# A change to a kernel

A Trainium2 kernel in raw Bass. Each change is traced through the code before it is run; then its result is given, and at the end why.

## The inputs

From the reference program:

~~~python
D_MODEL = 1024
BATCH = 1
SEQ = 256
DEPTH = 2
N_A_LAYERS = DEPTH // 2
N_B_LAYERS = DEPTH - N_A_LAYERS
MLSTM_HEADS = 4
MLSTM_INNER = 2 * D_MODEL
MLSTM_HEAD_DIM = MLSTM_INNER // MLSTM_HEADS
CONV_WIDTH = 4
MLSTM_CHUNK = 128
ATTN_HEADS = 16
ATTN_HEAD_DIM = D_MODEL // ATTN_HEADS
MOBA_BLOCK = 256
MOBA_TOPK = 3
MOBA_QCHUNK = 32
N_EXPERTS = 16
N_GROUPS = 4
EXPERTS_PER_GROUP = N_EXPERTS // N_GROUPS
MOE_TOPK = 2
D_FF_EXPERT = 512
MOE_ROW_BLOCK = 256
DEEPNORM_ALPHA = (2.0 * DEPTH) ** 0.25
DEEPNORM_BETA = (8.0 * DEPTH) ** -0.25
LN_EPS = 1e-5
N_MOD_PER_LAYER = 6
D_FF = 2816
FFN_RESID = 0.5
EPS = 1e-6
GM_WIDTH = 512
GM_GROUPS = 4
GM_GROUP_DIM = GM_WIDTH // GM_GROUPS
GM_CHUNK = 128
MLA_HEADS = 8
MLA_Q_RANK = 384
MLA_KV_RANK = 256
MLA_NOPE = 64
MLA_ROPE = 32
MLA_QK_DIM = MLA_NOPE + MLA_ROPE
MLA_V = 64
MLA_WIDTH = MLA_HEADS * MLA_V
ROPE_THETA = 10000.0
Q_BLOCK = 128
SSD_HEADS = 8
SSD_HEAD_DIM = 64
SSD_INNER = SSD_HEADS * SSD_HEAD_DIM
SSD_GROUPS = 2
def setup_inputs(seed=0):
    out = dict(first_inputs(seed))
    for name, value in second_inputs(seed + 1).items():
        if name != "x":
            out[name + "_2"] = value
    return out
def setup_inputs(seed=0):
    import zlib
    import numpy as np
    out = dict(_drawn_inputs(seed))
    spreads = {}
    factors = {'a_gn_g': 8.0,
     'a_skip': 8.0,
     'gm_v_norm_2': 7.39,
     'mla_q_norm_2': 8.0,
     'mla_kv_norm_2': 5.56,
     'mla_q_gain_2': 8.0,
     'mla_k_gain_2': 8.0,
     'ssd_conv_b_2': 3.019}
    for name, (base, spread) in spreads.items():
        noise = np.random.default_rng([zlib.crc32(name.encode()), seed]).standard_normal(out[name].shape)
        drawn = base * np.exp(spread * noise) if base else spread * noise
        out[name] = __import__('jax').numpy.asarray(drawn.astype(out[name].dtype))
    for name, factor in factors.items():
        out[name] = (out[name] * factor).astype(out[name].dtype)
    return out
~~~

## The kernel

This version passes the check below. Parts that the changes do not touch are left out, as marked.

~~~python
from contextlib import ExitStack
import numpy as np
# ... lines 3 to 8 stand in the diff
AX = mybir.AxisListType
P = 128
T = 256
TT = T // P
D = 1024
DC = D // P
DEPTH = 2
# ... lines 16 to 20 left out
DI = 2 * D
# ... lines 22 to 27 left out
AD = D // AH
NE = 16
# ... lines 30 to 32 left out
FF = 2816
# ... lines 34 to 54 left out
WSLOTS = 4
WCOLS = DC * (512 + SH)
ADA_FIRST = 6
ADA_UNITS = (DEPTH * 6 + 2) * D // 512
ADA_IN = [[n for n in range(ADA_FIRST, ADA_UNITS) if (n - ADA_FIRST) * 8 // (ADA_UNITS - ADA_FIRST) == i]
          for i in range(8)]
HB = 128
SLOTS = 64
PAIRS = NE // 2
PAIR_UNITS = 6
PAIR_LOOP = (1, PAIRS // 2 - 1)
# ... lines 66 to 71 stand in the diff
    [("conv_b", 16), ("gn_g", 16), ("skip", 16), ("ffn1", 16), ("mix", 16), ("ffn2", 16), ("gmv", 8), ("ssdn", 8),
     ("qn", 6)],
    [("conv_w2", 64), ("conv_b2", 16)],
]
SOURCES = {"b_ada": "b_ada", "c": "c", "kvn": "mla_kv_norm_2", "ln_g": "ln_g", "ln_b": "ln_b", "conv_w": "a_conv_w",
           "conv_b": "a_conv_b", "gn_g": "a_gn_g", "skip": "a_skip", "ffn1": "ffn1_norm_2", "mix": "mix_norm_2",
           "ffn2": "ffn2_norm_2", "gmv": "gm_v_norm_2", "ssdn": "ssd_norm_2", "qn": "mla_q_norm_2",
           "conv_w2": "ssd_conv_w_2", "conv_b2": "ssd_conv_b_2"}
class Signal:
    def __init__(self, sem):
        self.sem, self.seen = sem, {}
    def upto(self, who, n=1):
        self.seen[who] = self.seen.get(who, 0) + n
        return self.seen[who]
def build(nc, A, out):
    ctx = ExitStack()
    with ctx:
        def sb(name, shape, dt=F32):
            return ctx.enter_context(nc.sbuf_tensor(name, shape, dt))
        def sem(name):
            return ctx.enter_context(nc.semaphore(name))
        wring = sb("wring", [P, WSLOTS, WCOLS])
        X = sb("X", [P, DC, T])
# ... lines 95 to 101 stand in the diff
        upper = sb("upper", [P, TT, T])
        strict = sb("strict", [P, TT, T])
        neg_st = sb("neg_st", [P, TT, T])
        neg_qk = sb("neg_qk", [P, TT, T])
        alibi = sb("alibi", [P, TT, T])
        slot_no = sb("slot_no", [P, SLOTS])
        over_flag = sb("over_flag", [1, DEPTH], I32)
        mods = sb("mods", [P, 112])
        gmw = sb("gmw", [P, DEPTH, GMG, P])
        bsb = sb("bsb", [P, DEPTH, GMG, P])
        gainb = sb("gainb", [P, 2, DEPTH, QK])
        wr = sb("wr", [P, DC, NE])
        wif = sb("wif", [P, DIC, 2 * NH])
        bif = sb("bif", [NH, 2])
        brb = sb("brb", [P, NE])
        dtb = sb("dtb", [P, DEPTH, SH])
        alb = sb("alb", [P, DEPTH, SH])
        dsk = sb("dsk", [P, DEPTH, SI // P])
        posi = sb("posi", [P, TT], I32)
        posf = sb("posf", [P, TT])
        invf = sb("invf", [P, HR])
        trig = sb("trig", [P, 2, TT, HR])
        rank4 = sb("rank4", [P, NGRP])
        rank16 = sb("rank16", [P, NE])
        eps_ln = sb("eps_ln", [P, 1])
        eps_rms = sb("eps_rms", [P, 1])
# ... lines 128 to 133 stand in the diff
            return yacc[m // 2][:, (m % 2) * T:(m % 2 + 1) * T]
        def view(off, *shape, parts=P):
            n = int(np.prod(shape))
            v = arena[0:parts, off:off + n]
            if len(shape) == 2:
                return v.rearrange("p (a b) -> p a b", a=shape[0])
            if len(shape) == 3:
                return v.rearrange("p (a b c) -> p a b c", a=shape[0], b=shape[1])
            return v
        col = {}
        for t, rows in enumerate(TABLE):
# ... lines 145 to 157 left out
        w_landed = [sem(f"w_landed{i}") for i in range(WSLOTS)]
        bank_full = [sem(f"bank_full{i}") for i in range(4)]
        bank_drained = [sem(f"bank_drained{i}") for i in range(4)]
# ... lines 161 to 167 left out
        dve_steps = sem("dve_steps")
        consts_derived = sem("consts_derived")
        c_ready = sem("c_ready")
        h_ready = Signal(sem("h_ready"))
# ... lines 172 to 188 left out
        hc_ready = Signal(sem("hc_ready"))
        hsq_ready = Signal(sem("hsq_ready"))
# ... lines 191 to 196 stand in the diff
        flagged = sem("flagged")
        scattered = sem("scattered")
        over_landed, over_filled, over_moved, over_up, over_silu, over_scaled, over_hid, over_down = (
            [sem(f"over_{what}{l}") for l in range(DEPTH)]
            for what in ("landed", "filled", "moved", "up", "silu", "scaled", "hid", "down"))
        down_done = Signal(sem("down_done"))
# ... lines 203 to 226 left out
        uses = {}
        freed = []
# ... lines 229 to 234 left out
        def drained(name):
            k = uses[name]
            return bank_drained[k % 4], k // 4 + 1
        def drain_sem(name):
            return bank_drained[uses[name] % 4]
        def pair_use(l, i, odd, step):
            steps = LAST_STEPS if isinstance(i, int) and 2 * i + odd == PAIRS - 1 else PAIR_STEPS
# ... lines 242 to 246 left out
        def pair_drained(l, i, odd, step):
            b, n = pair_use(l, i, odd, step)
            return bank_drained[b], n + 1
        def pair_bank(l, i, odd, step):
            return bank[pair_use(l, i, odd, step)[0]]
        def pair_drain_sem(l, i, odd, step):
            return bank_drained[pair_use(l, i, odd, step)[0]]
# ... lines 254 to 279 left out
        Htok = view(0, TT, D)
# ... lines 281 to 286 left out
        ye = view(5120, D)
        S_e = view(6144, T)
# ... lines 289 to 296 stand in the diff
        ka = view(2048, DC, T)
        va = view(4096, TT, D)
# ... lines 299 to 328 left out
        def _(pe):
            mm = nc.tensor.matmul
            def fill(name):
                k = len(uses)
                uses[name] = k
                if k >= 4:
                    pe.wait_ge(bank_drained[k % 4], k // 4)
                return bank[k % 4]
            def filled(name, ins):
                ins.then_inc(bank_full[uses[name] % 4], 1)
            def weights(tag):
# ... lines 340 to 342 left out
                pe.wait_ge(w_landed[u % WSLOTS], 48 * (u // WSLOTS + 1))
# ... lines 344 to 346 left out
            def product(name, w, rhs, fresh=None, part=P):
                b = fill(name)
                n = w.shape[1]
                for k in range(n):
                    if fresh is not None:
                        pe.wait_ge(fresh.sem, fresh.upto("pe"))
                    last = mm(b[0:part, 0:T], w[:, k, :], rhs[:, k, :], start=(k == 0), stop=(k == n - 1))
                filled(name, last)
            def column_sums(name, src, n, fresh=None, moved=None):
                b = fill(name)
                for k in range(n):
                    if fresh is not None:
                        pe.wait_ge(fresh.sem, fresh.upto("pe"))
# ... lines 360 to 377 left out
            def ada_unit(n):
                w = weights(f"ada{n}")[:, 0:DC * 512].rearrange("p (k n) -> p k n", k=DC)
                b = fill(f"ada{n}")
                for k in range(DC):
                    g = 32 * (k % 4)
                    last = mm(b[g:g + 32, :], cT[:, k, :], w[:, k, :], start=(k < 4), stop=(k >= DC - 4),
                              skip_group_check=True)
# ... lines 385 to 438 left out
            for h in range(NH):
# ... lines 440 to 471 left out
                for k in range(DHC):
                    mm(b[:, 0:T], km[:, k, 0:P], qm[:, k, :], start=(k == 0), stop=(k == DHC - 1))
                for k in range(DHC):
                    last = mm(b[:, T + P:2 * T], km[:, k, P:T], qm[:, k, P:T], start=(k == 0), stop=(k == DHC - 1))
# ... lines 476 to 479 left out
                mm(b[:, 0:T], ident[0:NH, h:h + 1].broadcast_to([NH, P]), lrow[5][:, :], start=True, stop=True)
                filled(f"mbc{h}", mm(b[:, T:2 * T], ident[0:NH, h:h + 1].broadcast_to([NH, P]), lrow[6][:, :], start=True, stop=True))
# ... lines 482 to 484 left out
            for n in range(D // 256):
# ... lines 486 to 491 left out
            def layer_norm(tag, y=None):
                column_sums(f"{tag}.mean", X, DC, None if y else sum_ready, y)
# ... lines 494 to 524 stand in the diff
                with pe.Fori(1, turns) as i:
                    for j in range(BODY):
                        up(i, j + 1)
                        down(i, j)
                for j in range(rest):
# ... lines 530 to 540 stand in the diff
                    for k in range(DC):
                        if i == 0:
                            pe.wait_ge(h_ready.sem, h_ready.upto("pe"))
                        last = mm(b[:, i * NE:(i + 1) * NE], H[:, k, i * P:(i + 1) * P], wr[:, k, :],
                                  start=(k == 0), stop=(k == DC - 1))
                filled(f"logits{l}", last)
                for n in range(2 * TT):
                    i, half = divmod(n, 2)
                    b = fill(f"ht{l}.{n}")
                    for c in range(4):
                        last = nc.tensor.transpose(b[:, c * P:(c + 1) * P], H[:, 4 * half + c, i * P:(i + 1) * P],
# ... lines 552 to 555 left out
                for i in range(TT):
                    for j in range(i + 1):
                        last = mm(b[:, i * NE:(i + 1) * NE], upper[:, j, i * P:(i + 1) * P], mask_t[:, j, :],
                                  start=(j == 0), stop=(j == i))
                filled(f"rank{l}", last)
            def gather(banks):
                for k in range(DC):
                    for i in range(TT):
                        last = mm(banks[k // 4][:, (k % 4) * P:(k % 4 + 1) * P], Htok[:, i, k * P:(k + 1) * P],
# ... lines 565 to 567 left out
            def moe(l):
# ... lines 569 to 577 left out
                u0, k0 = len(tags), len(uses)
                uses[f"moe{l}.g0"] = k0
                def unit(i, odd, n, k, cols):
                    u = u0 + PAIR_UNITS * odd + n
                    pe.wait_ge(w_landed[u % WSLOTS], i * (48 * 2 * PAIR_UNITS // WSLOTS) + 48 * (u // WSLOTS + 1))
                    return wring[:, u % WSLOTS, 0:k * cols].rearrange("p (k n) -> p k n", k=k)
                def take(i, odd, step):
                    b, n = pair_use(l, i, odd, step)
                    pe.wait_ge(bank_drained[b], n)
                    return bank[b]
                def done(i, odd, step, ins):
                    ins.then_inc(bank_full[pair_use(l, i, odd, step)[0]], 1)
# ... lines 590 to 595 left out
                def pair(i, odd):
                    first, last_pair = (isinstance(i, int) and 2 * i + odd == p for p in (0, PAIRS - 1))
                    for n in range(2):
                        pe.wait_ge(*(drained(names[n]) if first else pair_drained(l, i, odd - 1, f"xg{n}")))
# ... lines 600 to 621 left out
                    for step in ("S", "d0", "d1"):
                        pe.wait_ge(*pair_drained(l, i, odd, step))
# ... lines 624 to 640 left out
            def general(l, last_uses):
                for k in last_uses:
                    pe.wait_ge(bank_drained[k % 4], k // 4 + 1)
# ... lines 644 to 656 left out
                with pe.Fori(0, NE) as e:
                    pe.wait_ge(over_landed[l], e * 48 + 48)
                    for n in range(blocks):
# ... lines 660 to 665 left out
                        for m in range(DC):
                            last = mm(ysum(m), wd[:, n, m * P:(m + 1) * P], hid_o, start=False, stop=False,
                                      skip_group_check=True)
# ... lines 669 to 700 left out
            for name, src, fresh in (("k", H2, h2_ready), ("v", H2, None), ("q", H, h_ready)):
                for n in range(2):
# ... lines 703 to 712 left out
                    for m in range(4):
                        product(f"b{name}{4 * n + m}", w[:, :, m * P:(m + 1) * P], src, fresh if n + m == 0 else None)
# ... lines 715 to 733 left out
            routing(1)
            moe(1)
# ... lines 736 to 742 stand in the diff
                    return weights(t + tag)[:, 0:k * n].rearrange("p (k n) -> p k n", k=k)
                w = unit("u", DC, GMW)
                for m in range(4):
                    product(f"{t}u{m}", w[:, :, m * P:(m + 1) * P], H, h_ready if m == 0 else None)
                used_by(f"{t}u3")
                def token_major(name, i, w, src, n):
                    b = fill(name)
                    for k in range(w.shape[1]):
                        last = mm(b[:, 0:n], src[:, k, i * P:(i + 1) * P], w[:, k, :],
# ... lines 752 to 754 left out
                for i in range(TT):
                    token_major(f"{t}v{i}", i, w, H, GMW)
                used_by(f"{t}v1")
                w = unit("cq", DC, QR)
                for m in range(QR // P):
                    product(f"{t}cq{m}", w[:, :, m * P:(m + 1) * P], H)
                used_by(f"{t}cq2")
                w = unit("ckv", DC, KVR + ROPE)
                for m in range(KVR // P):
                    product(f"{t}ckv{m}", w[:, :, m * P:(m + 1) * P], H)
# ... lines 765 to 863 left out
                for n in range(NB):
                    for hf in range(2):
                        w = unit(f"g{n}.{hf}", DC, 512)
                        for m in range(4):
                            product(f"{t}g{n}.{4 * hf + m}", w[:, :, m * P:(m + 1) * P], H)
                        used_by(f"{t}g{n}.{4 * hf + 3}")
                    w = unit(f"br{n}", 4, D)
# ... lines 871 to 880 left out
                for hf in range(2):
                    w = unit(f"o{hf}", DC, 512)
                    for m in range(4):
# ... lines 884 to 890 stand in the diff
                    b = fill(f"out{i}.{hf}")
                    for m in range(4):
                        last = nc.tensor.transpose(b[:, m * P:(m + 1) * P], X[:, 4 * hf + m, i * P:(i + 1) * P], ident[:, :])
                    filled(f"out{i}.{hf}", last)
        def swiglu_turns(steps):
            return divmod(steps, BODY)
        @block.scalar
        def _(act):
            f = nc.scalar.activation
            def evac(name, dst, src=None, func=ACT.Copy, last=True, **kw):
                act.wait_ge(*full(name))
                ins = f(dst, bank_of(name)[0:dst.shape[0], 0:T] if src is None else src, func, **kw)
                if last:
                    ins.then_inc(drain_sem(name), 1)
            for t, rows in enumerate(TABLE):
                r = 0
                for name, n in rows:
                    act.dma_start(prow[r:r + n, t, :], A[SOURCES[name]].flatten().rearrange("(r p) -> r p", p=P)) \
                        .then_inc(rows_landed, 16)
                    r += n
            act.dma_start(xin, A["x"][0].rearrange("(i p) d -> p i d", p=P)).then_inc(x_landed, 16)
            with nc.allow_non_contiguous_dma(reason="small tables"):
                act.dma_start(wif[:, :, :], A["a_w_if"][0].rearrange("(k p) n -> p k n", p=P)).then_inc(small_landed, 16)
                act.dma_start(bif[:, :], A["a_b_if"].rearrange("o (g h) -> h (o g)", h=NH)).then_inc(small_landed, 16)
                act.dma_start(wr[:, :, :], A["moe_w_router"].rearrange("(k p) n -> p k n", p=P)).then_inc(small_landed, 16)
                act.dma_start(brb[:, :], A["moe_b_router"].partition_broadcast(P)).then_inc(small_landed, 16)
                act.dma_start(posi[:, :], A["positions_2"].rearrange("o (i p) -> p (o i)", p=P)).then_inc(small_landed, 16)
                act.dma_start(dtb[:, :, :], A["ssd_dt_bias_2"].partition_broadcast(P)).then_inc(small_landed, 16)
                act.dma_start(alb[:, :, :], A["ssd_a_log_2"].partition_broadcast(P)).then_inc(small_landed, 16)
                act.dma_start(gmw[:, :, :, :], A["gm_w_s_2"].rearrange("l g t s -> t l g s")).then_inc(small_landed, 16)
                act.dma_start(bsb[:, :, :, :], A["gm_b_s_2"].partition_broadcast(P)).then_inc(small_landed, 16)
                act.dma_start(gainb[:, 0, :, :], A["mla_q_gain_2"].partition_broadcast(P)).then_inc(small_landed, 16)
                act.dma_start(gainb[:, 1, :, :], A["mla_k_gain_2"].partition_broadcast(P)).then_inc(small_landed, 16)
# ... lines 924 to 930 left out
            f(cT[:, :, :], pcol[:, t, r:r + DC].unsqueeze(2).broadcast_to([P, DC, 32]), ACT.Silu).then_inc(c_ready, 1)
# ... lines 932 to 936 left out
            def conv_silu(m, dst, bias, n):
                act.wait_ge(conv_summed.sem, conv_summed.upto("act"))
                f(dst[:, m, :], dst[:, m, :], ACT.Silu, bias=vec(bias, n)).then_inc(conv_ready.sem, 1)
# ... lines 940 to 985 left out
            def squares(fresh, moved=None):
                for k in range(DC):
                    if moved is None:
                        act.wait_ge(fresh.sem, fresh.upto("act"))
# ... lines 990 to 995 left out
            def rms_norm(tag, moved=None):
                squares(x_ready, moved)
                evac(f"{tag}.ms", nrm[:, 0, :], func=ACT.Sqrt, scale=1.0 / D, bias=eps_rms[:, :])
# ... lines 999 to 1004 left out
            def moe(l):
                for n in range(2):
                    evac(f"xg{l}.{n}", XG[:, 4 * n:4 * n + 4, :].rearrange("p k s -> p (k s)"), bank_of(f"xg{l}.{n}")[:, :])
                def move(i, odd, step, dst, func=ACT.Copy):
                    act.wait_ge(*pair_full(l, i, odd, step))
                    f(dst, pair_bank(l, i, odd, step)[:, :], func).then_inc(pair_drain_sem(l, i, odd, step), 1)
                def pair(i, odd):
                    move(i, odd, "g", sge, ACT.Silu)
                    if not (isinstance(i, int) and 2 * i + odd == PAIRS - 1):
# ... lines 1014 to 1016 left out
                    move(i, odd, "d1", ye[:, 512:D])
# ... lines 1018 to 1020 left out
                with act.If(flag > 0):
                    act.wait_ge(over_filled[l], 1)
                    f(gT, bank[0][0:NE, 0:T], ACT.Copy).then_inc(over_moved[l], 1)
                    for e in range(0, NE, 2):
                        act.wait_ge(over_filled[l], e // 2 + 2)
                        f(gbc[:, e:e + 2, :].rearrange("p a t -> p (a t)"), bank[0][:, :], ACT.Copy) \
                            .then_inc(over_moved[l], 1)
                    with act.Fori(0, NE) as e:
# ... lines 1029 to 1046 stand in the diff
                    S, E, c = Ss[h % 2], Es[h % 2], 64 + 8 * (h % 2)
                    f(E[:, 0, 0:P], S[:, 0, 0:P], ACT.Exp, bias=sm[:, c:c + 1], accum_out=sm[:, c + 2:c + 3])
                    f(E[:, 1, :], S[:, 1, :], ACT.Exp, bias=sm[:, c + 1:c + 2], accum_out=sm[:, c + 3:c + 4]) \
# ... lines 1050 to 1078 left out
            routing(1)
            moe(1)
# ... lines 1081 to 1087 stand in the diff
                    evac(f"{t}u{m}", us[:, m, :], func=ACT.Gelu)
                for i in range(TT):
# ... lines 1090 to 1102 left out
                for m in range(4):
                    evac(f"{t}z{m}", zs[:, m, :], func=ACT.Silu)
# ... lines 1105 to 1151 left out
                    evac(f"{t}yms{g}", nrm[:, g, :], func=ACT.Sqrt, scale=1.0 / (SI // SG), bias=eps_rms[:, :])
                for n in range(NB):
# ... lines 1154 to 1160 stand in the diff
        @block.vector
        def _(dve):
            v = nc.vector
            tt, ts, stt = v.tensor_tensor, v.tensor_scalar, v.scalar_tensor_tensor
            steps = [0]
            def link(ins):
                ins.then_inc(dve_steps, 1)
                steps[0] += 1
                dve.wait_ge(dve_steps, steps[0])
# ... lines 1170 to 1175 left out
            for t, entries in enumerate(TABLE):
                n = sum(m for _, m in entries)
# ... lines 1178 to 1193 left out
            def finish_ada(n0, n1):
# ... lines 1195 to 1199 left out
                for g in range(c0, c1, 3 * DC):
                    first, end = (g + DC, g + 3 * DC) if g < DEPTH * 6 * DC else (g + DC, g + 2 * DC)
                    last = ts(mods[:, first:end], mods[:, first:end], 1.0, None, ALU.add)
                link(last)
            def modulate(dst, layer, s, ready):
                for k in range(DC):
                    ts(dst[:, k, :], X[:, k, :], mod(layer, s, 1, k), mod(layer, s, 0, k), ALU.mult, ALU.add) \
                        .then_inc(ready.sem, 1)
# ... lines 1208 to 1210 left out
            def scale_residual():
                dve.wait_ge(h_ready.sem, h_ready.upto("dve", DC))
# ... lines 1213 to 1244 left out
            for g in range(2):
                dve.wait_ge(*drained(f"gate{g}"))
# ... lines 1247 to 1252 left out
            tt(lrow[3], lrow[0], lrow[4], ALU.subtract).then_inc(stab_ready.sem, 1)
# ... lines 1254 to 1306 left out
            def layer_norm(tag, layer, s, y=None):
                for m in range(DC):
# ... lines 1309 to 1312 left out
                    else:
                        stt(X[:, m, :], ysum(m), mod(layer, s, 2, m), X[:, m, :], ALU.mult, ALU.add) \
                            .then_inc(sum_ready.sem, 1)
                dve.wait_ge(*full(f"{tag}.mean"))
                moved(f"{tag}.mean", ts(nrm[:, 1, :], bank_of(f"{tag}.mean")[:, 0:T], -1.0 / D, None, ALU.mult))
# ... lines 1318 to 1325 left out
                final = layer == DEPTH // 2 and s == 1
                for m in range(DC):
                    i = (layer * 2 + s) * DC + m
                    last = ts(X[:, m, :], X[:, m, :], vec("ln_g", i), vec("ln_b", i), ALU.mult, ALU.add)
                    if final:
# ... lines 1331 to 1343 stand in the diff
                gate, e, selp = s3(0, TT, NE), s3(32, TT, NE), s3(200, TT, NE)
                top, tot = sm[:, 192:194], sm[:, 194:196]
# ... lines 1346 to 1348 left out
                moved(f"logits{l}", tt(e, b, each(top, NE), ALU.subtract))
# ... lines 1350 to 1356 left out
                for n, (i, j) in enumerate([(i, j) for i in range(EPG) for j in range(i + 1, EPG)]):
# ... lines 1358 to 1393 left out
            def moe(l):
# ... lines 1395 to 1404 left out
                def pair(i, odd):
                    last_pair = isinstance(i, int) and 2 * i + odd == PAIRS - 1
                    if not last_pair:
                        first = isinstance(i, int) and 2 * i + odd == 0
                        dve.wait_ge(*(full(f"xg{l}.1") if first else pair_full(l, i, odd - 1, "xg1")))
# ... lines 1410 to 1415 left out
                    v.tensor_copy(S_e, pair_bank(l, i, odd, "S")[:, 0:T]).then_inc(pair_drain_sem(l, i, odd, "S"), 1)
                    if not last_pair:
                        weigh_slots(l, i, odd + 1)
                    dve.wait_ge(*pair_full(l, i, odd, "d0"))
                    v.tensor_copy(ye[:, 0:512], pair_bank(l, i, odd, "d0")[:, :]) \
                        .then_inc(pair_drain_sem(l, i, odd, "d0"), 1)
# ... lines 1422 to 1425 left out
                with dve.If(flag > 0):
                    blocks = FE // HB
                    dve.wait_ge(over_moved[l], NE // 2 + 1)
                    with dve.Fori(0, NE) as e:
                        for n in range(blocks):
                            dve.wait_ge(over_silu[l], e * blocks + n + 1)
                            tt(sgw_o, sg_o, gbc[:, bass.ds(e, 1), :].rearrange("p a t -> p (a t)"), ALU.mult) \
                                .then_inc(over_scaled[l], 1)
# ... lines 1434 to 1453 stand in the diff
                link(last)
                def scores(h):
# ... lines 1456 to 1497 left out
            modulate(H, 0, 1, h_ready)
# ... lines 1499 to 1505 left out
            modulate(H, 1, 0, h_ready)
# ... lines 1507 to 1510 left out
            modulate(H, 1, 1, h_ready)
            scale_residual()
            routing(1)
            moe(1)
# ... lines 1515 to 1529 stand in the diff
                dve.wait_ge(vsq_ready.sem, vsq_ready.upto("dve", 2))
                link(v.reciprocal(sm[:, 80:82], sm[:, 80:82]))
                for i in range(TT):
# ... lines 1533 to 1542 left out
                for name, src, n, gain, r in (("cq", cq, 3, "qn", 0), ("ckv", ckv, 2, "kvn", 1)):
                    dve.wait_ge(*drained(f"{t}{name}ms"))
                    link(v.reciprocal(nrm[:, r, :], nrm[:, r, :]))
                    for m in range(n):
                        last = stt(src[:, m, :], src[:, m, :], vec(gain, l * n + m), nrm[:, r, :], ALU.mult, ALU.mult)
# ... lines 1548 to 1551 left out
                for g in range(GMG):
                    dve.wait_ge(*full(f"{t}sp{g}"))
# ... lines 1554 to 1556 left out
                    dve.wait_ge(*drained(f"{t}sp{g}"))
# ... lines 1558 to 1631 left out
                for n in range(NB):
                    for m in range(DC):
                        name, gate = f"{t}br{n}.{m}", sig[n % 2][:, m, :]
                        dve.wait_ge(*full(name))
                        dve.wait_ge(*drained(f"{t}g{n}.{m}"))
                        moved(name, tt(H2[:, m, :] if n == 0 else gate, bank_of(name)[:, 0:T], gate, ALU.mult))
                        dve.wait_ge(*drained(name))
                        if n:
                            last = tt(H2[:, m, :], H2[:, m, :], gate, ALU.add)
                            if n == NB - 1:
                                last.then_inc(merged_ready.sem, 1)
                            else:
                                link(last)
# ... lines 1645 to 1651 stand in the diff
            nxt = [0]
            def slot_free(u):
                if u >= WSLOTS:
                    sp.wait_ge(*freed[u - WSLOTS])
            def load(tag, *pieces):
                u = nxt[0]
                nxt[0] += 1
# ... lines 1659 to 1661 left out
                for n, (src, k) in enumerate(pieces):
                    cols = src.shape[1]
                    inc = 48 - 16 * (len(pieces) - 1) if n == 0 else 16
                    sp.dma_start(wring[:, u % WSLOTS, o:o + k * cols].rearrange("p (k n) -> p k n", k=k),
                                 src.rearrange("(k p) n -> p k n", p=P)).then_inc(w_landed[u % WSLOTS], inc)
# ... lines 1667 to 1673 stand in the diff
                    u = (u0 + j) % WSLOTS
                    wg, wu, wd = sources(i, j)
                    o = DC * HB
                    for n, src in enumerate((wg, wu)):
# ... lines 1678 to 1695 stand in the diff
                mats = [A[f"moe_w_{name}"][l].rearrange("e (k p) n -> p e k n", p=P) for name in ("gate", "up", "down")]
                def pair(i, odd):
                    for n in range(PAIR_UNITS):
                        u = u0 + PAIR_UNITS * odd + n
                        if isinstance(i, int):
                            slot_free(u + 2 * PAIR_UNITS * i)
                        else:
                            back, of = divmod(n - WSLOTS, PAIR_UNITS)
                            sp.wait_ge(*pair_full(l, i, odd + back, ("g", "u", "d1")[of // 2]))
                        src, e = mats[n // 2], 2 * odd + n % 2
                        one = slice(4 * i + e, 4 * i + e + 1) if isinstance(i, int) else bass.ds(i * 4 + e, 1)
                        k = src.shape[2]
                        sp.dma_start(wring[:, u % WSLOTS, 0:D * FE // P].rearrange("p (k n) -> p k n", k=k),
                                     src[:, one, :, :].rearrange("p e k n -> p (e k) n")) \
                            .then_inc(w_landed[u % WSLOTS], 48)
                all_pairs(sp, pair)
                nxt[0] += PAIRS * PAIR_UNITS
                sp.wait_ge(flagged, l + 1)
                flag = sp.value_load(over_flag[0:1, l:l + 1], min_val=0, max_val=1)
                with sp.If(flag > 0):
                    sp.wait_ge(*freed[nxt[0] - 1])
                    def expert(one):
                        for n, src in enumerate(mats):
# ... lines 1719 to 1722 left out
                    with sp.Fori(1, NE) as e:
                        sp.wait_ge(over_down[l], e * (FE // HB))
                        expert(bass.ds(e, 1))
                    sp.wait_ge(over_down[l], NE * (FE // HB))
            def ffn(w_in, w_out):
                def sources(i, j):
                    def cols(o):
                        return bass.ds(i * (BODY * HB) + (o + j * HB), HB)
                    return (w_in[:, cols(0)].rearrange("(k p) n -> p k n", p=P),
                            w_in[:, cols(FF)].rearrange("(k p) n -> p k n", p=P), w_out[cols(0), :])
                return sources
            for n in range(ADA_FIRST):
                ada(n)
            for n in range(2 * DI // 512):
                load(f"a_w_in{n}", (A["a_w_in"][0][:, n * 512:(n + 1) * 512], DC))
                for a in ADA_IN[n]:
                    ada(a)
            for h in range(NH):
                load(f"qk{h}", (A["a_wq"][0, h], DHC), (A["a_wk"][0, h], DHC))
                load(f"v{h}", (A["a_wv"][0, h], DHC))
            for n in range(D // 256):
                load(f"a_w_out{n}", (A["a_w_out"][0][:, n * 256:(n + 1) * 256], DIC))
            moe(0)
            for name, src, o in (("k", A["b_w_kv"], 0), ("v", A["b_w_kv"], D), ("q", A["b_wq"][0], 0)):
                for n in range(2):
                    load(f"b{name}{n}", (src[:, o + n * 512:o + (n + 1) * 512], DC))
            for n in range(2):
# ... lines 1750 to 1756 stand in the diff
                    load(t + tag, (w[:, o:o + n], DC))
                load(t + "uq", (A["mla_w_uq_2"][l], QR // P))
                load(t + "ukv", (A["mla_w_ukv_2"][l], KVR // P))
                for n in range(NB):
                    for hf in range(2):
                        o = O_G + n * D + hf * 512
                        load(f"{t}g{n}.{hf}", (w[:, o:o + 512], DC))
# ... lines 1764 to 1770 stand in the diff
                    sp.wait_ge(*drained(f"out{i}.{hf}"))
            sp.dma_start(out[0].rearrange("(i p) d -> p i d", p=P), xo).then_inc(out_landed, 16)
            sp.wait_ge(out_landed, 16)
        @block.gpsimd
        def _(pool):
            g = nc.gpsimd
            n_steps = [0]
            def link(ins):
                ins.then_inc(pool_steps, 1)
                n_steps[0] += 1
                pool.wait_ge(pool_steps, n_steps[0])
# ... lines 1782 to 1830 left out
~~~

## The check

Each version is built for the chip and then run in the instruction-level simulator with its race detector on. The run must end, and the outputs must be finite and agree with the reference within bounds. A version can fail by a data race, a semaphore race, a deadlock, NaN or inf, wrong values, a read of memory that it has not written, or a refusal by the build. The simulator fills memory that was never written with NaN and refuses most reads of bytes that still belong to an earlier tile.

## Change 1, to the kernel above

~~~diff
--- before.py
+++ after.py
@@ -3,6 +3,7 @@
 import concourse.bass as bass
 from concourse import mybir
 F32 = mybir.dt.float32
+F32R = mybir.dt.float32r
 I32 = mybir.dt.int32
 ALU = mybir.AluOpType
 ACT = mybir.ActivationFunctionType
@@ -66,6 +67,7 @@
 PAIR_STEPS = ("g", "u", "xg0", "xg1", "hT", "S", "d0", "d1")
 LAST_STEPS = ("g", "u", "hT", "S", "d0", "d1")
 BODY = 4
+STEPS = FF // HB
 TABLE = [
     [("b_ada", 112), ("c", 8), ("kvn", 4)],
     [("ln_g", 32), ("ln_b", 32), ("conv_w", 64)],
@@ -95,7 +97,6 @@
         H = sb("H", [P, DC, T])
         H2 = sb("H2", [P, DC, T])
         SQ = sb("SQ", [P, DC, T])
-        arena = sb("arena", [P, 18904])
         pcol = sb("pcol", [P, 4, P])
         ident = sb("ident", [P, P])
         ones = sb("ones", [P, P])
@@ -128,6 +129,16 @@
         one_c = sb("one_c", [P, 1])
         nrm = sb("nrm", [P, 2, T])
         sm = sb("sm", [P, 540])
+        with nc.sbuf_tensor("arena", [P, 18904], F32) as arena:
+            pass
+        w_hi = sb("w_hi", [P, 2, 3, DC * HB])
+        w_lo = sb("w_lo", [P, 2, 3, DC * HB])
+        h_hi = sb("h_hi", [P, DC, T])
+        h_lo = sb("h_lo", [P, DC, T])
+        hid_hi = sb("hid_hi", [P, 2, T])
+        hid_lo = sb("hid_lo", [P, 2, T])
+        hid = sb("hid", [P, T])
+        sg = sb("sg", [P, 2, T])
         bank = [ctx.enter_context(nc.psum_tensor(f"bank{i}", [P, 512], F32)) for i in range(4)]
         yacc = [ctx.enter_context(nc.psum_tensor(f"yacc{i}", [P, 512], F32)) for i in range(4)]
         def ysum(m):
@@ -191,6 +202,12 @@
         router_exp = Signal(sem("router_exp"))
         route_ready = Signal(sem("route_ready"))
         silu_ready = Signal(sem("silu_ready"))
+        h_ffn_ready = Signal(sem("h_ffn_ready"))
+        h_hi_ready = Signal(sem("h_hi_ready"))
+        h_lo_ready = Signal(sem("h_lo_ready"))
+        w_hi_ready, w_lo_ready = ([sem(f"{name}_{part}_ready") for name in ("gate", "up", "down")]
+                                  for part in ("hi", "lo"))
+        hid_ready = sem("hid_ready")
         slots_ready = sem("slots_ready")
         gated_ready = sem("gated_ready")
         over_summed = sem("over_summed")
@@ -289,8 +306,6 @@
         gbc = view(8192, NE, T)
         gT = view(12288, T, parts=NE)
         sg_o, sgw_o, hid_o = (view(12544 + 256 * i, T) for i in range(3))
-        sg = [view(4096 + 256 * i, T) for i in range(2)]
-        hid = [view(5120 + 256 * i, T) for i in range(2)]
         gate_t, mask_t, number_t, gate_o = (
             sm[:, a:a + TT * NE].rearrange("p (n m) -> p n m", n=TT) for a in (0, 304, 336, 200))
         qa = view(0, DC, T)
@@ -494,31 +509,37 @@
                 column_sums(f"{tag}.var", SQ, DC, squared)
             def rms_norm(tag):
                 column_sums(f"{tag}.ms", SQ, DC, squared)
-            def swiglu(tag, steps, fresh=None):
+            def swiglu(tag):
                 u0, k0, d0 = len(tags), len(uses), down_done.upto("base", 0)
-                def up(i, j, fresh=None):
-                    u, k = u0 + j, k0 + j
-                    w = wring[:, u % WSLOTS, 0:2 * DC * HB].rearrange("p (g k n) -> p g k n", g=2, k=DC)
-                    pe.wait_ge(w_landed[u % WSLOTS], i * 48 + 48 * (u // WSLOTS + 1))
-                    pe.wait_ge(bank_drained[k % 4], i + k // 4)
+                def r(ap):
+                    return ap.bitcast(F32R)
+                def up(i, j, fresh=False):
+                    k = k0 + j
+                    pe.wait_ge(bank_drained[k % 4], i * (BODY // 4) + k // 4)
                     b = bank[k % 4]
                     for g in range(2):
-                        for c in range(DC):
-                            if fresh is not None and g == 0:
-                                pe.wait_ge(fresh.sem, fresh.upto("pe"))
-                            last = mm(b[:, g * T:(g + 1) * T], w[:, g, c, :], H[:, c, :],
-                                      start=(c == 0), stop=(c == DC - 1))
+                        for n, (w, x) in enumerate(((w_hi, h_hi), (w_lo, h_hi), (w_hi, h_lo))):
+                            if n < 2:
+                                pe.wait_ge((w_hi_ready, w_lo_ready)[n][g], i * BODY + (d0 + j + 1))
+                            for c in range(DC):
+                                if fresh and g == 0 and n != 1:
+                                    part = h_lo_ready if n else h_hi_ready
+                                    pe.wait_ge(part.sem, part.upto("pe"))
+                                last = mm(b[:, g * T:(g + 1) * T], r(w[:, j % 2, g, c * HB:(c + 1) * HB]), r(x[:, c, :]),
+                                          start=(n + c == 0), stop=(n == 2 and c == DC - 1))
                     last.then_inc(bank_full[k % 4], 1)
                 def down(i, j, first=False, final=False):
-                    u, k = u0 + j, k0 + j
-                    w = wring[:, u % WSLOTS, 2 * DC * HB:2 * DC * HB + D]
-                    pe.wait_ge(bank_drained[k % 4], i + k // 4 + 1)
+                    for ready in (w_hi_ready, w_lo_ready):
+                        pe.wait_ge(ready[2], i * BODY + (d0 + j + 1))
+                    pe.wait_ge(hid_ready, i * BODY + (d0 + j + 1))
                     for m in range(DC):
-                        last = mm(ysum(m), w[:, m * P:(m + 1) * P], hid[j % 2], start=first and m % 2 == 0,
-                                  stop=final and m % 2 == 1, skip_group_check=True)
+                        for n, (w, x) in enumerate(((w_hi, hid_hi), (w_lo, hid_hi), (w_hi, hid_lo))):
+                            last = mm(ysum(m), r(w[:, j % 2, 2, m * P:(m + 1) * P]), r(x[:, j % 2, :]),
+                                      start=first and m % 2 == 0 and n == 0, stop=final and m % 2 == 1 and n == 2,
+                                      skip_group_check=True)
                     last.then_inc(down_done.sem, 1)
-                up(0, 0, fresh)
-                turns, rest = divmod(steps - 1, BODY)
+                up(0, 0, True)
+                turns, rest = divmod(STEPS - 1, BODY)
                 for j in range(BODY):
                     up(0, j + 1)
                     down(0, j, first=(j == 0))
@@ -530,11 +551,11 @@
                     up(turns, j + 1)
                     down(turns, j)
                 down(turns, rest, final=True)
-                for s in range(steps):
+                for s in range(STEPS):
                     uses[f"{tag}.{s}"] = k0 + s
                     tags.append(f"{tag}.{s}")
-                    freed.append((down_done.sem, d0 + s + 1))
-                down_done.upto("base", steps)
+                    freed.append((w_lo_ready[2], d0 + s + 1))
+                down_done.upto("base", STEPS)
             def routing(l):
                 b = fill(f"logits{l}")
                 for i in range(TT):
@@ -736,7 +757,7 @@
             layer_norm("ln11")
             for l in range(DEPTH):
                 rms_norm(f"f1{l}")
-                swiglu(f"f1{l}", FF // HB, h_ready)
+                swiglu(f"f1{l}")
                 rms_norm(f"mx{l}")
                 t = f"m{l}."
                 def unit(tag, k, n):
@@ -884,7 +905,7 @@
                         product(f"{t}o{4 * hf + m}", w[:, :, m * P:(m + 1) * P], H2, merged_ready if hf + m == 0 else None)
                     used_by(f"{t}o{4 * hf + 3}")
                 rms_norm(f"f2{l}")
-                swiglu(f"f2{l}", FF // HB, h_ready)
+                swiglu(f"f2{l}")
             pe.wait_ge(x_ready.sem, DC * (1 + 2 * DEPTH))
             for i in range(TT):
                 for hf in range(2):
@@ -1029,18 +1050,41 @@
                         for n in range(FE // HB):
                             act.wait_ge(over_up[l], e * (FE // HB) + n + 1)
                             f(sg_o, bank[1][:, 0:T], ACT.Silu).then_inc(over_silu[l], 1)
-            def swiglu(tag, steps):
-                k0 = uses[f"{tag}.0"]
-                def step(i, j):
+            def swiglu(tag, n):
+                k0, d0, u0 = uses[f"{tag}.0"], n * STEPS, tags.index(f"{tag}.0")
+                def high(i, j, part):
+                    u = u0 + j
+                    act.wait_ge(w_landed[u % WSLOTS], i * 48 + 48 * (u // WSLOTS + 1))
+                    f(w_hi[:, j % 2, part, :].bitcast(F32R), wring[:, u % WSLOTS, part * DC * HB:(part + 1) * DC * HB],
+                      ACT.Copy).then_inc(w_hi_ready[part], 1)
+                def step(i, j, ahead=2):
                     k = k0 + j
                     act.wait_ge(bank_full[k % 4], i + k // 4 + 1)
-                    f(sg[j % 2], bank[k % 4][:, 0:T], ACT.Silu).then_inc(silu_ready.sem, 1)
-                turns, rest = swiglu_turns(steps)
-                with act.Fori(0, turns) as i:
+                    f(sg[:, j % 2, :], bank[k % 4][:, 0:T], ACT.Silu).then_inc(silu_ready.sem, 1)
+                    if ahead == 2:
+                        for part in range(2):
+                            high(i, j + 2, part)
+                    if ahead >= 1:
+                        if not (isinstance(i, int) and i == j == 0):
+                            act.wait_ge(down_done.sem, i * BODY + (d0 + j))
+                        high(i, j + 1, 2)
+                high(0, 0, 0)
+                for k in range(DC):
+                    act.wait_ge(h_ffn_ready.sem, h_ffn_ready.upto("act"))
+                    f(h_hi[:, k, :].bitcast(F32R), H[:, k, :], ACT.Copy).then_inc(h_hi_ready.sem, 1)
+                    if k == 3:
+                        high(0, 0, 1)
+                high(0, 1, 0)
+                high(0, 1, 1)
+                high(0, 0, 2)
+                turns, rest = swiglu_turns(STEPS)
+                for j in range(BODY):
+                    step(0, j)
+                with act.Fori(1, turns) as i:
                     for j in range(BODY):
                         step(i, j)
                 for j in range(rest):
-                    step(turns, j)
+                    step(turns, j, min(2, rest - 1 - j))
             def attention(tag, heads, o):
                 def exps(h):
                     act.wait_ge(score_ready.sem, score_ready.upto("act"))
@@ -1081,7 +1125,7 @@
             layer_norm("ln11")
             for l in range(DEPTH):
                 rms_norm(f"f1{l}")
-                swiglu(f"f1{l}", FF // HB)
+                swiglu(f"f1{l}", 2 * l)
                 rms_norm(f"mx{l}")
                 t = f"m{l}."
                 for m in range(4):
@@ -1154,7 +1198,7 @@
                     for m in range(DC):
                         evac(f"{t}g{n}.{m}", sig[n % 2][:, m, :], func=ACT.Sigmoid)
                 rms_norm(f"f2{l}", f"{t}o")
-                swiglu(f"f2{l}", FF // HB)
+                swiglu(f"f2{l}", 2 * l + 1)
             for i in range(TT):
                 for hf in range(2):
                     evac(f"out{i}.{hf}", xo[:, i, hf * 512:(hf + 1) * 512], bank_of(f"out{i}.{hf}")[:, :])
@@ -1331,13 +1375,13 @@
                         last.then_inc(x_ready.sem, 1)
                 if not final:
                     link(last)
-            def rms_norm(tag, gain, l):
+            def rms_norm(tag, gain, l, ready):
                 dve.wait_ge(*drained(f"{tag}.ms"))
                 link(v.reciprocal(nrm[:, 0, :], nrm[:, 0, :]))
                 for k in range(DC):
                     stt(H[:, k, :], X[:, k, :], vec(gain, l * DC + k), nrm[:, 0, :], ALU.mult, ALU.mult) \
-                        .then_inc(h_ready.sem, 1)
-                dve.wait_ge(h_ready.sem, h_ready.upto("dve", DC))
+                        .then_inc(ready.sem, 1)
+                dve.wait_ge(ready.sem, ready.upto("dve", DC))
             def routing(l):
                 def s3(a, n, m):
                     return sm[:, a:a + n * m].rearrange("p (n m) -> p n m", n=n)
@@ -1434,20 +1478,45 @@
                             dve.wait_ge(over_scaled[l], e * blocks + n + 1)
                             tt(hid_o, sgw_o, bank[1][:, T:2 * T], ALU.mult).then_inc(over_hid[l], 1)
                     dve.wait_ge(over_down[l], NE * blocks)
-            def swiglu(tag, n_steps):
-                k0 = uses[f"{tag}.0"]
-                s0 = silu_ready.upto("dve", 0)
-                def step(i, j):
+            def swiglu(tag, n):
+                k0, d0, u0 = uses[f"{tag}.0"], n * STEPS, tags.index(f"{tag}.0")
+                def low(i, j, part):
+                    dve.wait_ge(w_hi_ready[part], i * BODY + (d0 + j + 1))
+                    tt(w_lo[:, j % 2, part, :].bitcast(F32R),
+                       wring[:, (u0 + j) % WSLOTS, part * DC * HB:(part + 1) * DC * HB], w_hi[:, j % 2, part, :],
+                       ALU.subtract).then_inc(w_lo_ready[part], 1)
+                def step(i, j, ahead=2):
                     k = k0 + j
-                    dve.wait_ge(silu_ready.sem, i * BODY + s0 + j + 1)
-                    tt(hid[j % 2], sg[j % 2], bank[k % 4][:, T:2 * T], ALU.mult).then_inc(bank_drained[k % 4], 1)
-                turns, rest = swiglu_turns(n_steps)
-                with dve.Fori(0, turns) as i:
+                    dve.wait_ge(silu_ready.sem, i * BODY + (d0 + j + 1))
+                    if not (isinstance(i, int) and i == j == 0):
+                        dve.wait_ge(hid_ready, i * BODY + (d0 + j))
+                    up = bank[k % 4][:, T:2 * T]
+                    tt(hid[:, :], sg[:, j % 2, :], up, ALU.mult)
+                    tt(hid_hi[:, j % 2, :].bitcast(F32R), sg[:, j % 2, :], up, ALU.mult).then_inc(bank_drained[k % 4], 1)
+                    dve.wait_ge(bank_drained[k % 4], i + k // 4 + 1)
+                    tt(hid_lo[:, j % 2, :].bitcast(F32R), hid[:, :], hid_hi[:, j % 2, :], ALU.subtract) \
+                        .then_inc(hid_ready, 1)
+                    if ahead == 2:
+                        for part in range(2):
+                            low(i, j + 2, part)
+                    if ahead >= 1:
+                        low(i, j + 1, 2)
+                low(0, 0, 0)
+                for k in range(DC):
+                    dve.wait_ge(h_hi_ready.sem, h_hi_ready.upto("dve"))
+                    tt(h_lo[:, k, :].bitcast(F32R), H[:, k, :], h_hi[:, k, :], ALU.subtract).then_inc(h_lo_ready.sem, 1)
+                low(0, 0, 1)
+                low(0, 1, 0)
+                low(0, 1, 1)
+                low(0, 0, 2)
+                turns, rest = swiglu_turns(STEPS)
+                for j in range(BODY):
+                    step(0, j)
+                with dve.Fori(1, turns) as i:
                     for j in range(BODY):
                         step(i, j)
                 for j in range(rest):
-                    step(turns, j)
-                silu_ready.upto("dve", n_steps)
+                    step(turns, j, min(2, rest - 1 - j))
             def attention(tag, heads, score):
                 for i in range(2):
                     last = v.memset(Ss[i][:, 0, P:T], NEG)
@@ -1515,15 +1584,15 @@
             layer_norm("ln11", 1, 1)
             done = [0]
             def half_step(tag):
-                swiglu(tag, FF // HB)
-                done[0] += FF // HB
+                swiglu(tag, done[0] // STEPS)
+                done[0] += STEPS
                 dve.wait_ge(down_done.sem, done[0])
                 for m in range(DC):
                     stt(X[:, m, :], ysum(m), 0.5, X[:, m, :], ALU.mult, ALU.add).then_inc(x_ready.sem, 1)
             for l in range(DEPTH):
-                rms_norm(f"f1{l}", "ffn1", l)
+                rms_norm(f"f1{l}", "ffn1", l, h_ffn_ready)
                 half_step(f"f1{l}")
-                rms_norm(f"mx{l}", "mix", l)
+                rms_norm(f"mx{l}", "mix", l, h_ready)
                 t = f"m{l}."
                 v.memset(xb[:, :, 0:PAD], 0.0).then_inc(pad_cleared.sem, 1)
                 dve.wait_ge(pad_cleared.sem, pad_cleared.upto("dve"))
@@ -1645,7 +1714,7 @@
                 for m in range(DC):
                     dve.wait_ge(*full(f"{t}o{m}"))
                     moved(f"{t}o{m}", tt(X[:, m, :], bank_of(f"{t}o{m}")[:, 0:T], X[:, m, :], ALU.add))
-                rms_norm(f"f2{l}", "ffn2", l)
+                rms_norm(f"f2{l}", "ffn2", l, h_ffn_ready)
                 half_step(f"f2{l}")
         @block.sync
         def _(sp):
@@ -1667,7 +1736,7 @@
                     o += k * cols
             def ada(n):
                 load(f"ada{n}", (A["w_ada"][:, n * 512:(n + 1) * 512], DC))
-            def swiglu(tag, steps, sources):
+            def swiglu(tag, sources):
                 u0, d0 = nxt[0], freed[nxt[0]][1] - 1
                 assert tags[u0] == f"{tag}.0"
                 def step(i, j):
@@ -1678,18 +1747,18 @@
                         sp.dma_start(wring[:, u, n * o:(n + 1) * o].rearrange("p (k n) -> p k n", k=DC), src) \
                             .then_inc(w_landed[u], 16)
                     sp.dma_start(wring[:, u, 2 * o:2 * o + D], wd).then_inc(w_landed[u], 16)
-                turns, rest = swiglu_turns(steps)
+                turns, rest = swiglu_turns(STEPS)
                 for j in range(BODY):
                     slot_free(u0 + j)
                     step(0, j)
                 with sp.Fori(1, turns) as i:
                     for j in range(BODY):
-                        sp.wait_ge(down_done.sem, i * BODY + (d0 + j + 1 - BODY))
+                        sp.wait_ge(w_lo_ready[2], i * BODY + (d0 + j + 1 - BODY))
                         step(i, j)
                 for j in range(rest):
-                    sp.wait_ge(down_done.sem, turns * BODY + d0 + j + 1 - BODY)
+                    sp.wait_ge(w_lo_ready[2], turns * BODY + d0 + j + 1 - BODY)
                     step(turns, j)
-                nxt[0] += steps
+                nxt[0] += STEPS
             def moe(l):
                 u0 = nxt[0]
                 assert tags[u0] == f"moe{l}.0.0"
@@ -1750,7 +1819,7 @@
                 load(f"bo{n}", (A["b_wo"][0][:, n * 512:(n + 1) * 512], DC))
             moe(1)
             for l in range(DEPTH):
-                swiglu(f"f1{l}", FF // HB, ffn(A["ffn1_w_in_2"][l], A["ffn1_w_out_2"][l]))
+                swiglu(f"f1{l}", ffn(A["ffn1_w_in_2"][l], A["ffn1_w_out_2"][l]))
                 t, w = f"m{l}.", A["w_in_2"][l]
                 for tag, o, n in (("u", O_U, GMW), ("v", O_V, GMW), ("cq", O_CQ, QR), ("ckv", O_CKV, KVR + ROPE),
                                   ("z", O_Z, SI), ("xbc0", O_XBC, 512), ("xbc1", O_XBC + 512, 512 + SH)):
@@ -1764,7 +1833,7 @@
                     load(f"{t}br{n}", (A["w_branch_2"][l, n], 4))
                 for hf in range(2):
                     load(f"{t}o{hf}", (A["w_out_2"][l][:, hf * 512:(hf + 1) * 512], DC))
-                swiglu(f"f2{l}", FF // HB, ffn(A["ffn2_w_in_2"][l], A["ffn2_w_out_2"][l]))
+                swiglu(f"f2{l}", ffn(A["ffn2_w_in_2"][l], A["ffn2_w_out_2"][l]))
             assert nxt[0] == len(tags)
             for i in range(TT):
                 for hf in range(2):
~~~

### Trace

1. The diff, in order.
 - Adds `F32R`, and `STEPS = FF // HB` = 2816 // 128 = 22.
 - `arena` moves behind `sm` and is opened and closed at once; `w_hi`, `w_lo`, `h_hi`, `h_lo`, `hid_hi`, `hid_lo`, `hid`, `sg` follow it. The views `sg` and `hid` go.
 - New semaphores: `h_ffn_ready`, `h_hi_ready`, `h_lo_ready`, three `w_hi_ready`, three `w_lo_ready`, `hid_ready`.
 - PE `swiglu`: three float32r products in place of one, new waits, `freed` now on `w_lo_ready[2]`.
 - ACT `swiglu`: rounds weights and H (`high`); first turn peeled.
 - DVE `rms_norm` takes its signal; `swiglu` gains `low`, `hid_hi`, `hid_lo`.
 - SP: slot reuse waits on `w_lo_ready[2]`.

2. Space. The new tensors hold 6144 + 6144 + 2048 + 2048 + 512 + 512 + 256 + 512 = 18176 floats, below the arena's 18904. They fit in the released bytes, so the top stays at the arena's end. This rests on a stack-like allocator, and on `view` slicing the handle after its context ends; both are builder behaviour that the printed lines do not settle.

3. Can arena data and FFN buffers be live together? `high(0, 0, 0)` waits only for `w_landed`, but sits after ACT's `rms_norm`. Before f2 that norm goes through `squares(x_ready, moved)` and the drains of `{t}o{m}`; those products read `H2` after `merged_ready`, which follows all branch products and the last `sig` read. Before f10 it waits for `x_ready` from ln11, after the MoE. DVE's first `low` follows its own `rms_norm`. In the other direction, mixer writes by ACT and DVE follow `dve.wait_ge(down_done.sem, done[0])` directly or through `x_ready`. `xb` padding is cleared again in each layer and `Ss` in each attention call. Pool's lines are left out. No printed access overlaps.

4. H path. `rms_norm(..., h_ffn_ready)` gives 8 increments; ACT waits one per k and writes `h_hi`; DVE waits `h_hi_ready` per k and writes `h_lo`. PE in `up(0, 0, True)` waits `h_hi_ready` for n = 0 and `h_lo_ready` for n = 2, in g = 0; n = 1 reads `h_hi` already waited for. `h_ready` loses 8 increments per FFN together with DVE's and PE's 8 each; the mx call still raises it by 8 and `product` waits 8. Consistent in the printed lines.

5. Weight waits, first trips. ACT order: high(0) gate, up, then high(1) gate, up, then high(0) down. DVE low follows the same order. PE `up(0,0)` needs counts d0+1 of gate and up: met. `up(0,1)` needs d0+2: met from the prologue. `down(0,0)` needs `w_*_ready[2]` d0+1 and `hid_ready` d0+1: met by DVE step 0 before its `low(0, 2, …)`. ACT step 0 writes index 2 gate/up and index 1 down. No circular wait here.

6. Middle trip, step s. ACT waits for `up(s)`, does silu, then `high(s+2)`, then waits `down_done` ≥ d0+s, i.e. `down(s-1)`. PE runs `up(s)`, `down(s-1)`, `up(s+1)`. `down(s-1)` needs `hid_ready` d0+s and the down weights made in step s-1; neither needs ACT's stalled part of step s. Unit s+2 needs `low(s-2, 2)`, done in DVE step s-3. The pipeline advances.

7. Last trips. PE: divmod(21, 4) = 5, 1, so the loop covers ups 5–20 with the peeled part, then up 21, down 20, down 21. ACT and DVE: divmod(22, 4) = 5, 2. Loop trip i = 4 with j = 2, 3 prepares gate/up of 20 and 21; step 20 has ahead = 1 and makes the down weights of 21; step 21 has ahead = 0. Each weight count reaches exactly d0+22, which matches `n * STEPS` of the next FFN.

8. Is a half overwritten while still read? `w_hi[s%2]` gate/up is rewritten after `bank_full` of `up(s)`; `up(s)` itself waited for `w_lo_ready`, so DVE's reads are over too. `w_lo` gate/up: DVE has passed silu s, hence `up(s)`. The down halves are rewritten after `down(s-1)`, DVE inheriting that from `w_hi_ready[2]`. `hid_hi`/`hid_lo[s%2]` were read by `down(s-2)`, which precedes `up(s)`; the Trainium skill, page "TensorE: Matmul & The Clock Gate", states that matmuls complete in program order. `sg[s%2]`: `down(s-2)` waited for `hid_ready` of s-2, after DVE's `sg` read. All close.

9. DVE step: the first `tt` writes `hid`, the second writes `hid_hi` and raises `bank_drained`; the wait `i + k // 4 + 1` precedes the subtract. Is `hid` landed? The Trainium skill, page "PSUM — Partial Sum Buffer", calls the VectorE queue strict FIFO, and the "VectorE: DVE Perf Modes" page says one intervening DVE op removes the stale read; here there is a semaphore as well. The single `hid` is guarded by `hid_ready` ≥ d0+s. Step 0 skips that wait, but the previous FFN's `down_done` covers it.

10. `wring` reuse. A slot is read by three `high` and three `low`; part 2's `low` is DVE's last for a unit, and each `low` waits for its `high`. So `freed` on `w_lo_ready[2]` is sufficient. SP's `d0 = freed[...][1] - 1` still gives the step base. Parts at 0, 1024, 2048 match SP's `o = 1024` layout. `w_landed` waits for all 48, as PE did.

11. PSUM. In `up`, start is only n = c = 0 for each g; g = 1 clears bits after g = 0 has finished. In `down`, start is at even m with n = 0 on the first step; odd m finds clear bits and overwrites, then n = 1, 2 accumulate. That matches the `first_mm` rule. DVE reads one PSUM operand per instruction and only after ACT's silu, while PE is on another bank.

12. Types. Every float32r matmul operand is written through a `bitcast(F32R)` output by ACT or DVE: `w_hi`, `w_lo`, `h_hi`, `h_lo`, `hid_hi`, `hid_lo`. hi·hi + lo·hi + hi·lo omits only lo·lo, so the error should be small. The Trainium skill does not say how float32r rounds. The left-out lines hide the semaphore total; ten more are added against the 256 on the core, of which some are reserved.

13. Weighing. No printed line shows a race, cycle or wrong count. The riskiest access is ACT's early `high(0, 0, 0)` into recycled arena bytes, closed by its place after `rms_norm`; what remains is builder treatment of the closed arena and hidden pool work. The forecast is a pass.

Verdict before the run: it passes the check (chance of passing: 82 in 100).

### Result

The version passed the check.

## Why change 1 passed

A near version failed with a data race:

~~~text
RaceCondition: Single-core race (core 0)
WRITE(H) without proper synchronization with prior op READ(H) which is Activation instruction #396, but this WRITE is only synchronized with Activation instructions through #394.
Prior Instruction I-10087 : ACT Activation wait:S[h_ready]>=1 out=[dt.float32r@h_hi_set:[[2048, 128], [1, 256]]] in=[dt.float32@H_set:[[2048, 128], [1, 256]], 0, 1, 0] func=ActivationFunctionType.Copy  update:S[h_hi_ready]++1
[cut]
~~~

From that version to this one:

~~~diff
--- before.py
+++ after.py
@@ -203,4 +203,5 @@
         route_ready = Signal(sem("route_ready"))
         silu_ready = Signal(sem("silu_ready"))
+        h_ffn_ready = Signal(sem("h_ffn_ready"))
         h_hi_ready = Signal(sem("h_hi_ready"))
         h_lo_ready = Signal(sem("h_lo_ready"))
@@ -1070,5 +1071,5 @@
                 high(0, 0, 0)
                 for k in range(DC):
-                    act.wait_ge(h_ready.sem, h_ready.upto("act"))
+                    act.wait_ge(h_ffn_ready.sem, h_ffn_ready.upto("act"))
                     f(h_hi[:, k, :].bitcast(F32R), H[:, k, :], ACT.Copy).then_inc(h_hi_ready.sem, 1)
                     if k == 3:
@@ -1375,11 +1376,11 @@
                 if not final:
                     link(last)
-            def rms_norm(tag, gain, l):
+            def rms_norm(tag, gain, l, ready):
                 dve.wait_ge(*drained(f"{tag}.ms"))
                 link(v.reciprocal(nrm[:, 0, :], nrm[:, 0, :]))
                 for k in range(DC):
                     stt(H[:, k, :], X[:, k, :], vec(gain, l * DC + k), nrm[:, 0, :], ALU.mult, ALU.mult) \
-                        .then_inc(h_ready.sem, 1)
-                dve.wait_ge(h_ready.sem, h_ready.upto("dve", DC))
+                        .then_inc(ready.sem, 1)
+                dve.wait_ge(ready.sem, ready.upto("dve", DC))
             def routing(l):
                 def s3(a, n, m):
@@ -1590,7 +1591,7 @@
                     stt(X[:, m, :], ysum(m), 0.5, X[:, m, :], ALU.mult, ALU.add).then_inc(x_ready.sem, 1)
             for l in range(DEPTH):
-                rms_norm(f"f1{l}", "ffn1", l)
+                rms_norm(f"f1{l}", "ffn1", l, h_ffn_ready)
                 half_step(f"f1{l}")
-                rms_norm(f"mx{l}", "mix", l)
+                rms_norm(f"mx{l}", "mix", l, h_ready)
                 t = f"m{l}."
                 v.memset(xb[:, :, 0:PAD], 0.0).then_inc(pad_cleared.sem, 1)
@@ -1714,5 +1715,5 @@
                     dve.wait_ge(*full(f"{t}o{m}"))
                     moved(f"{t}o{m}", tt(X[:, m, :], bank_of(f"{t}o{m}")[:, 0:T], X[:, m, :], ALU.add))
-                rms_norm(f"f2{l}", "ffn2", l)
+                rms_norm(f"f2{l}", "ffn2", l, h_ffn_ready)
                 half_step(f"f2{l}")
         @block.sync
~~~

ACT now reads `H` to build `h_hi`, and that read is where the near version broke. A `Signal` keeps one count per waiter: `upto("act")` counts from zero, so ACT's first wait is for 1. `h_ready` has far higher increments by then: the printed `modulate(H, 0, 1, h_ready)`, `modulate(H, 1, 0, h_ready)` and `modulate(H, 1, 1, h_ready)` give 24, and no printed ACT line consumes any.

The near version waited on `h_ready` from ACT. Its message shows `wait:S[h_ready]>=1` on I-10087, which writes `h_hi`: old increments satisfy it. ACT can read `H` before DVE's `stt` writes it. The write is likely that `stt` of `rms_norm`; the message cuts its name. The write is ordered only through #394, likely the `.ms` evacuation, while the read is #396.

The passing version uses `act.wait_ge(h_ffn_ready.sem, h_ffn_ready.upto("act"))`. Only the f1 and f2 calls of `rms_norm` raise that signal: 8 increments per call, with 8 consumed by ACT and 8 by DVE, so the counts agree from the first FFN through the fourth. The mx call keeps `h_ready`, which PE consumes in `product`. The rule, from the code: each waiter's count must include every earlier increment of a `Signal`.

The trace in hindsight. The forecast was right. Step 4 decided it with "8 increments; ACT waits one per k", though it did not say why ACT could not use `h_ready`, and step 13 ranked another access as riskiest.

Step 6 is false where it says "down weights made in step s-1": `high(i, j + 1, 2)` and `low(i, j + 1, 2)` in step s-2 make those of s-1. Its conclusion stands.

The pass settles, for the simulator, the doubts on the closed arena in step 2, on left-out lines in step 3 and on the semaphore total in step 12. The chip: not run.

To carry over. When an engine becomes a new waiter on a per-waiter counted signal, check that its count includes every earlier increment; otherwise its first waits pass on old increments, which a separate signal cures.
